# Deferred q/k transposes in `qk_proj`, and an earlier start for the `conv_out` stream

A Trainium2 kernel in Tile, reviewed for correctness before it was run.

## The reference

~~~python
import math
import jax, jax.numpy as jnp
from jax import lax
import numpy as np
D_MODEL = 1024
BATCH = 1
SEQ = 1024
DEPTH = 1
MIX_WIDTH = D_MODEL
ATTN_WIDTH = MIX_WIDTH // 2
CONV_WIDTH = MIX_WIDTH - ATTN_WIDTH
DIFF_HEAD_DIM = 64
V_HEAD_DIM = 2 * DIFF_HEAD_DIM
N_ATTN_HEADS = ATTN_WIDTH // V_HEAD_DIM
CONV_KERNEL = 31
FFN_HIDDEN = ((-(-8 * D_MODEL // 3) + 255) // 256) * 256
PLE_DIM = 256
Q_BLOCK = 128
IN_COLS = 3 * ATTN_WIDTH + 2 * CONV_WIDTH
EPS = 1e-6
kernel_name = "hybrid_diffattn_conformer_conv_block"
def alibi_slopes(n_heads):
    return np.array([2.0 ** (-8.0 * (h + 1) / n_heads) for h in range(n_heads)], dtype=np.float32)
def rmsnorm(x, gain):
    x32 = x.astype(jnp.float32)
    y = x32 * lax.rsqrt(jnp.mean(x32 * x32, axis=-1, keepdims=True) + EPS)
    return (y * gain.astype(jnp.float32)).astype(x.dtype)
def layernorm(x, gain, bias):
    x32 = x.astype(jnp.float32)
    mu = jnp.mean(x32, axis=-1, keepdims=True)
    xc = x32 - mu
    y = xc * lax.rsqrt(jnp.mean(xc * xc, axis=-1, keepdims=True) + EPS)
    return (y * gain.astype(jnp.float32) + bias.astype(jnp.float32)).astype(x.dtype)
def diff_attention(q, k, v, lam):
    B, S = q.shape[0], q.shape[1]
    nblk = S // Q_BLOCK
    scale = DIFF_HEAD_DIM ** -0.5
    slopes = jnp.asarray(alibi_slopes(N_ATTN_HEADS))
    key_pos = jnp.arange(S, dtype=jnp.int32)
    q_blocks = jnp.moveaxis(q.reshape(B, nblk, Q_BLOCK, N_ATTN_HEADS, 2, DIFF_HEAD_DIM), 1, 0)
    starts = jnp.arange(nblk, dtype=jnp.int32) * Q_BLOCK
    def block(args):
        q_blk, start = args
        s = jnp.einsum('bqhmd,bkhmd->bhmqk', q_blk, k).astype(jnp.float32) * scale
        q_pos = start + jnp.arange(Q_BLOCK, dtype=jnp.int32)
        dist = jnp.abs(q_pos[:, None] - key_pos[None, :]).astype(jnp.float32)
        s = s - slopes[:, None, None, None] * dist
        a = jax.nn.softmax(s, axis=-1)
        w = a[:, :, 0] - lam * a[:, :, 1]
        return jnp.einsum('bhqk,bkhe->bqhe', w.astype(v.dtype), v)
    o = lax.map(block, (q_blocks, starts))
    return jnp.moveaxis(o, 0, 1).reshape(B, S, N_ATTN_HEADS, V_HEAD_DIM)
def conformer_conv(a, g, conv_w, conv_b, ln_g, ln_b):
    u = a * jax.nn.sigmoid(g)
    rhs = conv_w[:, None, :].astype(u.dtype)
    y = lax.conv_general_dilated(
        u, rhs, window_strides=(1,),
        padding=[(CONV_KERNEL // 2, CONV_KERNEL // 2)],
        dimension_numbers=('NWC', 'WIO', 'NWC'),
        feature_group_count=CONV_WIDTH) + conv_b.astype(u.dtype)
    y = layernorm(y, ln_g, ln_b)
    return jax.nn.silu(y)
def setup_inputs(seed: int = 0) -> dict:
    key = jax.random.key(seed)
    ks = jax.random.split(key, 24)
    f32 = jnp.float32
    def nrm(k, shape, scale):
        return jax.random.normal(k, shape, f32) * scale
    def gain(k, shape):
        return 1.0 + 0.05 * jax.random.normal(k, shape, f32)
    L = DEPTH
    return {
        "x": nrm(ks[0], (BATCH, SEQ, D_MODEL), 1.0),
        "p": nrm(ks[1], (DEPTH, BATCH, SEQ, PLE_DIM), 1.0),
        "attn_norm": gain(ks[2], (L, D_MODEL)),
        "w_in": nrm(ks[3], (L, D_MODEL, IN_COLS), D_MODEL ** -0.5),
        "q_norm": gain(ks[4], (L, DIFF_HEAD_DIM)),
        "k_norm": gain(ks[5], (L, DIFF_HEAD_DIM)),
        "lambda_q1": nrm(ks[6], (L, DIFF_HEAD_DIM), 0.1),
        "lambda_k1": nrm(ks[7], (L, DIFF_HEAD_DIM), 0.1),
        "lambda_q2": nrm(ks[8], (L, DIFF_HEAD_DIM), 0.1),
        "lambda_k2": nrm(ks[9], (L, DIFF_HEAD_DIM), 0.1),
        "head_norm": gain(ks[10], (L, V_HEAD_DIM)),
        "conv_w": nrm(ks[11], (L, CONV_KERNEL, CONV_WIDTH), CONV_KERNEL ** -0.5),
        "conv_b": nrm(ks[12], (L, CONV_WIDTH), 0.02),
        "conv_ln_g": gain(ks[13], (L, CONV_WIDTH)),
        "conv_ln_b": nrm(ks[14], (L, CONV_WIDTH), 0.02),
        "w_out": nrm(ks[15], (L, MIX_WIDTH, D_MODEL), MIX_WIDTH ** -0.5),
        "ffn_norm": gain(ks[16], (L, D_MODEL)),
        "w_gate": nrm(ks[17], (L, D_MODEL, FFN_HIDDEN), D_MODEL ** -0.5),
        "w_up": nrm(ks[18], (L, D_MODEL, FFN_HIDDEN), D_MODEL ** -0.5),
        "w_down": nrm(ks[19], (L, FFN_HIDDEN, D_MODEL), FFN_HIDDEN ** -0.5),
        "ple_norm": gain(ks[20], (L, D_MODEL)),
        "w_ple_gate": nrm(ks[21], (L, D_MODEL, D_MODEL), D_MODEL ** -0.5),
        "w_ple_proj": nrm(ks[22], (L, PLE_DIM, D_MODEL), PLE_DIM ** -0.5),
    }
def reference(x, p, attn_norm, w_in, q_norm, k_norm, lambda_q1, lambda_k1, lambda_q2, lambda_k2,
              head_norm, conv_w, conv_b, conv_ln_g, conv_ln_b, w_out, ffn_norm, w_gate, w_up,
              w_down, ple_norm, w_ple_gate, w_ple_proj):
    B, S = x.shape[0], x.shape[1]
    splits = [ATTN_WIDTH, 2 * ATTN_WIDTH, 3 * ATTN_WIDTH, 3 * ATTN_WIDTH + CONV_WIDTH]
    for i in range(DEPTH):
        h = rmsnorm(x, attn_norm[i])
        proj = h @ w_in[i]
        q, k, v, conv_a, conv_g = jnp.split(proj, splits, axis=-1)
        q = rmsnorm(q.reshape(B, S, N_ATTN_HEADS, 2, DIFF_HEAD_DIM), q_norm[i])
        k = rmsnorm(k.reshape(B, S, N_ATTN_HEADS, 2, DIFF_HEAD_DIM), k_norm[i])
        v = v.reshape(B, S, N_ATTN_HEADS, V_HEAD_DIM)
        lam_init = 0.8 - 0.6 * math.exp(-0.3 * i)
        lam = (jnp.exp(jnp.sum(lambda_q1[i].astype(jnp.float32) * lambda_k1[i].astype(jnp.float32)))
               - jnp.exp(jnp.sum(lambda_q2[i].astype(jnp.float32) * lambda_k2[i].astype(jnp.float32)))
               + lam_init)
        o = diff_attention(q, k, v, lam)
        o = rmsnorm(o, head_norm[i]) * (1.0 - lam_init)
        attn_out = o.reshape(B, S, ATTN_WIDTH)
        conv_out = conformer_conv(conv_a, conv_g, conv_w[i], conv_b[i], conv_ln_g[i], conv_ln_b[i])
        mix = jnp.concatenate([attn_out, conv_out], axis=-1)
        x = x + mix @ w_out[i]
        h = rmsnorm(x, ffn_norm[i])
        x = x + (jax.nn.silu(h @ w_gate[i]) * (h @ w_up[i])) @ w_down[i]
        gate = jax.nn.sigmoid(rmsnorm(x, ple_norm[i]) @ w_ple_gate[i])
        x = x + gate * (p[i] @ w_ple_proj[i])
    return x
_drawn_inputs = setup_inputs
def setup_inputs(seed=0):
    import zlib
    import numpy as np
    out = dict(_drawn_inputs(seed))
    spreads = {}
    factors = {'lambda_q1': 184.04,
     'lambda_k2': 200.0,
     'conv_b': 4.334,
     'conv_ln_g': 2.72,
     'conv_ln_b': 7.948,
     'ple_norm': 26.15,
     'q_norm': 4.344,
     'k_norm': 3.82,
     'head_norm': 2.886,
     'lambda_k1': 8.0,
     'ffn_norm': 2.883}
    for name, (base, spread) in spreads.items():
        noise = np.random.default_rng([zlib.crc32(name.encode()), seed]).standard_normal(out[name].shape)
        drawn = base * np.exp(spread * noise) if base else spread * noise
        out[name] = __import__('jax').numpy.asarray(drawn.astype(out[name].dtype))
    for name, factor in factors.items():
        out[name] = (out[name] * factor).astype(out[name].dtype)
    return out
~~~

## The kernel before

This version passed the check below.

Parts that the change does not touch are left out, as marked.

~~~python
import math
from contextlib import ExitStack, contextmanager
import concourse.bass as bass
import concourse.tile as tile
from concourse import mybir
from concourse._compat import with_exitstack
F32 = mybir.dt.float32
F32R = mybir.dt.float32r
BF16 = mybir.dt.bfloat16
AF = mybir.ActivationFunctionType
ALU = mybir.AluOpType
AX = mybir.AxisListType
PSUM = bass.MemoryType.PSUM
DRAM = bass.MemoryType.DRAM
P = 128
S = 1024
D = 1024
NT = S // P
KT = D // P
HID = 2816
NHID = HID // P
NH = 4
HD = 64
CW = 512
NCT = CW // P
TAPS = 31
PAD = TAPS // 2
PLE = 256
EPS = 1e-6
LAM_INIT = 0.8 - 0.6 * math.exp(-0.3 * 0)
VSCALE = 2.0 ** -10
SLOPES = [2.0 ** (-8.0 * (h + 1) / NH) for h in range(NH)]
NB = 16
CDELAY = 400
NVF = 4
ND = [23, 17, 17, 18]
OTB = 2
FSTART = 0
HNT = (0, 3)
NVL = 2
MV = (0, 0)
WV = (1, 3)
AVD = 80
QB = 2
FDELAY = 1000
@with_exitstack
def hybrid_block(ctx: ExitStack, tc: tile.TileContext, I, out):
    nc = tc.nc
    dma = nc.sync.dma_start
    const = ctx.enter_context(tc.tile_pool(name="const", bufs=1))
    dram = ctx.enter_context(tc.tile_pool(name="dram", bufs=1, space=DRAM))
    def f32(ap):
        return ap.bitcast(F32)
    def psum_pool(name):
        return tc.tile_pool(name=name, bufs=1, space=PSUM, reuse_waits="tile")
    def sb_pool(name, side=None):
        return tc.tile_pool(name=name, bufs=1, side=side, reuse_waits="tile")
    def split(h, l, src, eng_h=None, eng_l=None):
        if eng_h is None:
            nc.scalar.copy(h, src)
        else:
            eng_h.tensor_copy(h, src)
        (eng_l or nc.vector).tensor_sub(l, src, f32(h))
    def mm3(ps, lh, ll, rh, rl, first, last, more=False):
        nc.tensor.matmul(ps, lh, rh, start=first, stop=False, skip_group_check=more)
        nc.tensor.matmul(ps, lh, rl, start=False, stop=False, skip_group_check=more)
        nc.tensor.matmul(ps, ll, rh, start=False, stop=last, skip_group_check=more)
    @contextmanager
    def later(n):
        keep = tc.cur_priority
# ... lines 71 to 73 left out
    qh_d = [dram.tile([NH * P, 512], F32R, name=f"qh_d{c}") for c in range(2)]
    ql_d = [dram.tile([NH * P, 512], F32R, name=f"ql_d{c}") for c in range(2)]
    kh_d = dram.tile([NH * P, S], F32R, name="kh_d")
    kl_d = dram.tile([NH * P, S], F32R, name="kl_d")
    vh_d = dram.tile([S, CW], F32R, name="vh_d")
    vl_d = dram.tile([S, CW], F32R, name="vl_d")
    part_d = dram.tile([S, D], F32, name="part_d")
    pj_d = [dram.tile([P, 512], F32, name=f"pj_d{i}") for i in range(2 * NT)]
    bias_d = dram.tile([(NH + 1) * NB, S], F32R, name="bias_d")
    ident = const.tile([P, P], F32, name="ident")
    mhalf = const.tile([P, 1], F32, name="mhalf")
    nc.gpsimd.memset(mhalf, -0.5)
    def rstd_of(ms, n, pool, name):
        r = pool.tile([P, n], F32, name=name + "_r", tag="st_r", bufs=4)
        nc.vector.tensor_scalar_add(ms, ms, EPS)
        nc.gpsimd.tensor_tensor(r, ms, mhalf[:, 0:1].broadcast_to([P, n]), ALU.pow)
        return r
    def norm_transpose(xt, gain, t, hT, lT, pool, name, xn, tps=None):
        ss = pool.tile([P, 1], F32, name=name + "_ss", tag="nss", bufs=3)
        nc.scalar.activation(xn, xt, AF.Square, scale=D ** -0.5, accum_out=ss)
        r = rstd_of(ss, 1, pool, name)
        nc.vector.scalar_tensor_tensor(xn, xt, r, gain, ALU.mult, ALU.mult)
        half, tt = t // 4, t % 4
        for g in range(2):
            tp = (tps or tp_tile)(f"{name}_tp{g}")
            for k in range(4):
                kt = 4 * g + k
                nc.tensor.transpose(tp[:, k, :], xn[:, kt * P:(kt + 1) * P], ident)
            ts_ = slice(tt * P, (tt + 1) * P)
            split(hT[half][g][:, :, ts_], lT[half][g][:, :, ts_], tp)
    def load_w(rawp, hlp, raw_src, shape, name, nraw, nhl, eng_l=None):
        raw = rawp.tile(shape, F32, name=name + "_raw", tag="raw", bufs=nraw)
        dma(raw, raw_src)
        h = hlp.tile(shape, F32R, name=name + "_h", tag="whl", bufs=nhl)
        l = hlp.tile(shape, F32R, name=name + "_l", tag="whl", bufs=nhl)
        split(h, l, raw, None, eng_l)
        return h, l
    def w_set(rawp, hlps, src, c0, name, nraw, eng_l=None):
        res = {}
        def load(g, eng_l=eng_l):
# ... lines 114 to 123 left out
    def mm_tile(name):
        i = mmn[0] = (mmn[0] + 1) % mmn[1]
        if i < 2:
            return ps1.tile([P, 512], F32, name=name, tag=f"mm{i}", bufs=1)
        return psB.tile([P, 512], F32, name=name, tag=("av", "fl")[i - 2], bufs=1)
    lnn = [3, None]
    def ln_tile(name):
        i = lnn[0] = (lnn[0] + 1) % 4
        if i == 0:
            lnn[1] = ps1.tile([P, 2, 4, P], F32, name=name, tag="acc", bufs=1)
        if i < 2:
            return lnn[1][:, i]
        return psB.tile([P, 4, P], F32, name=name, tag=("av", "fl")[i - 2], bufs=1)
    def tp_tile(name):
        return psB.tile([P, 4, P], F32, name=name, tag="tp", bufs=2)
    es1 = ExitStack()
    nat = es1.enter_context(sb_pool("nat"))
    p1m = es1.enter_context(sb_pool("p1m"))
    rp1 = es1.enter_context(sb_pool("rp1"))
    hp = [None, es1.enter_context(sb_pool("hp1"))]
    wq = [es1.enter_context(sb_pool(f"wq{i}")) for i in range(4)]
    cv = es1.enter_context(sb_pool("cv"))
# ... lines 146 to 150 left out
    gain1 = p1g.tile([P, D], F32, name="gain1")
    hT = [[hp[i].tile([P, 4, 512], F32R, name=f"hT{i}{g}") for g in range(2)] for i in range(2)]
    lT = [[hp[i].tile([P, 4, 512], F32R, name=f"lT{i}{g}") for g in range(2)] for i in range(2)]
    x = I["x"][0]
    w_in = I["w_in"][0].rearrange("(k p) c -> p k c", p=P)
    def proj_tok(ps, t, ws):
        half, tt = t // 4, t % 4
        a = slice(tt * P, (tt + 1) * P)
        for k in range(KT):
            wh, wl = ws(k)
            mm3(ps, hT[half][k // 4][:, k % 4, a], lT[half][k // 4][:, k % 4, a], wh, wl, k == 0, k == KT - 1)
    wv_load, wv = w_set(rp1, [(wq[i], 2) for i in (0, 1, 2, 3)], w_in, 2 * CW, "wv", 3, nc.gpsimd)
    def v_tile(t, wv):
        ps = mm_tile(f"pv{t}")
        proj_tok(ps, t, wv)
        vh = nat.tile([P, CW], F32R, name=f"vh{t}", tag="nat", bufs=6)
        vl = nat.tile([P, CW], F32R, name=f"vl{t}", tag="nat", bufs=6)
        nc.scalar.activation(vh, ps, AF.Copy, scale=VSCALE)
        nc.vector.scalar_tensor_tensor(vl, ps, VSCALE, f32(vh), ALU.mult, ALU.subtract)
        dma(f32(vh_d[t * P:(t + 1) * P, :]), f32(vh))
        dma(f32(vl_d[t * P:(t + 1) * P, :]), f32(vl))
# ... lines 172 to 174 left out
    def pj_load(nms, i):
        raws = [rp1.tile([P, 2, 512], F32, name=f"{nm}{i}_raw", tag="raw", bufs=3) for nm in nms]
        for nm in nms:
            pq[nm, i] = [p0.tile([P, 2, 512], F32R, name=f"{nm}{i}_{w}") for w in "hl"]
        for k in range(2):
            for nm, raw in zip(nms, raws):
                h, l = pq[nm, i]
                dma(raw[:, k, :], {"p": pT, "w": wpp}[nm][:, k, i * 512:(i + 1) * 512])
                split(h[:, k, :], l[:, k, :], raw[:, k, :])
    def pj_tile(i):
        ch, t = i // NT, i % NT
        (ph, pl), (wh, wl) = pq["p", t // 4], pq["w", ch]
        a = slice(t % 4 * P, (t % 4 + 1) * P)
        ps = mm_tile(f"pj{i}")
        for k in range(2):
            mm3(ps, ph[:, k, a], pl[:, k, a], wh[:, k, :], wl[:, k, :], k == 0, k == 1)
        pj = nat.tile([P, CW], F32, name=f"pjs{i}", tag="nat", bufs=6)
        if i % 2:
            nc.scalar.copy(pj, ps)
        else:
            nc.vector.tensor_copy(pj, ps)
        dma(pj_d[i], pj)
    pj_load("pw", 0)
    for t in range(NT):
        xt = cvy.tile([P, D], F32, name=f"x{t}", tag="y", bufs=4)
# ... lines 200 to 209 left out
        xn = cv.tile([P, D], F32, name=f"xn{t}", tag="pr", bufs=4)
        norm_transpose(xt, gain1, t, hT, lT, p1m, f"n1_{t}", xn)
        for i in range(4):
            if t < 4:
                pj_tile(4 * t + i)
        if t >= NT - NVF:
            v_tile(t - (NT - NVF), wv)
    es0.close()
    wq += [es1b.enter_context(sb_pool(f"wq{i}")) for i in (4, 5)]
    cu = es1b.enter_context(sb_pool("cu"))
    vec = cu.tile([16, P], F32, name="vec", tag="sg", bufs=2)
# ... lines 221 to 224 left out
    for i, n in ((13, "q_norm"), (14, "k_norm")):
        for m in range(2):
            dma(vec[i:i + 1, m * HD:(m + 1) * HD], I[n])
    dma(vec[15:16, :], I["head_norm"])
    cwt = cu.tile([TAPS, CW], F32, name="cwt", tag="sg", bufs=2)
    dma(cwt, I["conv_w"][0])
    vtp = tp_tile("vtp")
    nc.tensor.transpose(vtp[:, 0, 0:16], vec, ident[:16, :16])
    cols = const.tile([P, 16], F32, name="cols")
    nc.vector.tensor_copy(cols, vtp[:, 0, 0:16])
    ctp = tp_tile("ctp")
    for j in range(NCT):
        nc.tensor.transpose(ctp[:, j, 0:TAPS], cwt[:, j * P:(j + 1) * P], ident[:TAPS, :TAPS])
    cw = cv.tile([P, NCT, TAPS], F32, name="cw")
    nc.vector.tensor_copy(cw, ctp[:, :, 0:TAPS])
    convb, lng, lnb, hng = cols[:, 0:4], cols[:, 4:8], cols[:, 8:12], cols[:, 12:13]
    qg = const.tile([P, 1], F32, name="qg")
    nc.vector.tensor_scalar_mul(qg, cols[:, 13:14], HD ** -0.5)
    kg = cols[:, 14:15]
    lamt = cu.tile([P, 4, HD], F32, name="lamt", tag="sg", bufs=2)
    for i, n in enumerate(("lambda_q1", "lambda_k1", "lambda_q2", "lambda_k2")):
        dma(lamt[:, i, :], I[n].to_broadcast([P, HD]))
    lamp = cu.tile([P, 2, HD], F32, name="lamp", tag="sg", bufs=2)
    for i in range(2):
        nc.vector.tensor_mul(lamp[:, i, :], lamt[:, 2 * i, :], lamt[:, 2 * i + 1, :])
    lams = const.tile([P, 2], F32, name="lams")
    nc.vector.tensor_reduce(lams, lamp, AX.X, ALU.add)
    lame = const.tile([P, 2], F32, name="lame")
    nc.scalar.activation(lame, lams, AF.Exp)
    neglam = const.tile([P, 1], F32, name="neglam")
    nc.vector.tensor_sub(neglam, lame[:, 1:2], lame[:, 0:1])
    nc.vector.tensor_scalar_add(neglam, neglam, -LAM_INIT)
    bt = cv.tile([(NH + 1) * NB, S], F32, name="bt", tag="pr", bufs=4)
    dma(bt, I["c_bias"])
    btr = cv.tile([(NH + 1) * NB, S], F32R, name="btr", tag="pr", bufs=4)
    nc.vector.tensor_copy(btr, bt)
    dma(f32(bias_d), f32(btr))
    dist = cu.tile([P, P], F32, name="dist", tag="sg", bufs=2)
    dma(dist, I["c_dist"])
    identb = const.tile([P, P], BF16, name="identb")
    nc.vector.tensor_copy(identb, ident)
    distb = const.tile([P, NH, P], BF16, name="distb")
# ... lines 267 to 269 left out
    def conv_tile(j, ndve, delay):
        ca, cg = 3 * CW + j * P, 4 * CW + j * P
        wa = load_w(rp1, wq[(4, 0, 2, 4)[j]], w_in[:, :, ca:ca + P], [P, KT, P], f"wa{j}", 3, 2, nc.gpsimd)
        wg = load_w(rp1, wq[(5, 1, 3, 5)[j]], w_in[:, :, cg:cg + P], [P, KT, P], f"wg{j}", 3, 2, nc.gpsimd)
        u = cu.tile([P, S + 2 * PAD], F32, name=f"u{j}", tag="u", bufs=3)
        nc.gpsimd.memset(u[:, 0:PAD], 0.0)
        nc.gpsimd.memset(u[:, PAD + S:], 0.0)
        for half in range(2):
            pa = mm_tile(f"pa{j}{half}")
            pg = mm_tile(f"pg{j}{half}")
            for ps, (wh, wl) in ((pg, wg), (pa, wa)):
                for k in range(KT):
                    mm3(ps, wh[:, k, :], wl[:, k, :], hT[half][k // 4][:, k % 4, :], lT[half][k // 4][:, k % 4, :],
                        k == 0, k == KT - 1)
            sg = cu.tile([P, 512], F32, name=f"sg{j}{half}", tag="sg", bufs=2)
            nc.scalar.activation(sg, pg, AF.Sigmoid)
            nc.vector.tensor_mul(u[:, PAD + half * 512:PAD + (half + 1) * 512], pa, sg)
        y = cvy.tile([P, S], F32, name=f"y{j}", tag="y", bufs=4)
        ys.append(y)
        y2 = cv.tile([P, S], F32, name=f"z{j}", tag="pr", bufs=4)
        with later(delay):
            nc.scalar.activation(y2, u[:, 0:S], AF.Identity, scale=cw[:, j, 0:1], bias=convb[:, j:j + 1])
            nd, np_ = list(range(1, ndve + 1)), list(range(ndve + 1, TAPS))
            k0 = nd[0]
            acc = ps1.tile([P, S], F32, name=f"acc{j}", tag="acc", bufs=1)
            nc.vector.tensor_scalar_mul(acc, u[:, k0:k0 + S], cw[:, j, k0:k0 + 1])
            for i in range(1, max(len(nd), len(np_) + 1)):
                if i < len(nd):
                    k = nd[i]
                    nc.vector.scalar_tensor_tensor(acc, u[:, k:k + S], cw[:, j, k:k + 1], acc, ALU.mult, ALU.add)
                if i <= len(np_):
                    k = np_[i - 1]
                    pr = cv.tile([P, S], F32, name=f"pr{j}_{k}", tag="pr", bufs=4)
                    nc.scalar.activation(pr, u[:, k:k + S], AF.Copy, scale=cw[:, j, k:k + 1])
                    nc.gpsimd.tensor_add(y2, y2, pr)
            nc.vector.tensor_add(y, acc, y2)
    def qk_proj(nm, c0, g, hd, ld, slots):
        load, ws = w_set(rp1, [(wq[i], 2) for i in slots], w_in, c0, "w" + nm, 3, nc.vector)
        for i in range(4):
            load(i)
        for t in range(NT):
            ps = mm_tile(f"p{nm}{t}")
            proj_tok(ps, t, ws)
            qn = p1m.tile([P, 8, HD], F32, name=f"n{nm}{t}", tag="sq", bufs=7)
            nc.scalar.copy(qn.rearrange("p a b -> p (a b)"), ps)
            sq = p1m.tile([P, 512], F32, name=f"sq{nm}{t}", tag="sq", bufs=7)
            nc.scalar.activation(sq, ps, AF.Square, scale=HD ** -0.5)
            ss = p1m.tile([P, 8], F32, name=f"ss{nm}{t}", tag="qss", bufs=4)
            nc.vector.tensor_reduce(ss, sq.rearrange("p (a b) -> p a b", b=HD), AX.X, ALU.add)
            r = rstd_of(ss, 8, p1m, f"r{nm}{t}")
            nc.vector.tensor_mul(qn, qn, r.unsqueeze(2).broadcast_to([P, 8, HD]))
            tp = tp_tile(f"t{nm}{t}")
            for h in range(NH):
                nc.tensor.transpose(tp[:, h, :], qn[:, 2 * h:2 * h + 2, :], ident)
            qh = nat.tile([P, NH, P], F32R, name=f"{nm}h{t}", tag="nat", bufs=6)
            ql = nat.tile([P, NH, P], F32R, name=f"{nm}l{t}", tag="nat", bufs=6)
            nc.scalar.activation(qh, tp, AF.Copy, scale=g)
            nc.vector.scalar_tensor_tensor(ql, tp, g, f32(qh), ALU.mult, ALU.subtract)
            for dst, src in ((hd, qh), (ld, ql)):
                c0 = t * P % dst[0].shape[1]
                dma(f32(dst[t // 4][:, c0:c0 + P]).rearrange("(h p) s -> p h s", p=P), f32(src))
    def conv_ln():
        yns = []
        for t in range(NT):
            if t % 2 == 0:
                ynp = cv.tile([P, 2, CW], F32, name=f"yn{t}", tag="pr", bufs=4)
            tp = ln_tile(f"ytp{t}")
            for j in range(NCT):
                nc.tensor.transpose(tp[:, j, :], ys[j][:, t * P:(t + 1) * P], ident)
            yn = ynp[:, t % 2, :]
            nc.scalar.copy(yn, tp.rearrange("p a b -> p (a b)"))
            yns.append(yn)
        for t in range(NT):
            yn = yns[t]
            st = cv.tile([P, 6], F32, name=f"yst{t}", tag="yst", bufs=2)
            nc.vector.bn_stats(st, yn)
            mv = cv.tile([P, 2], F32, name=f"ymv{t}", tag="ymv", bufs=4)
            nc.vector.bn_aggr(mv, st)
            r = rstd_of(mv[:, 1:2], 1, cv, f"yr{t}")
            nc.vector.tensor_scalar(yn, yn, mv[:, 0:1], r, ALU.subtract, ALU.mult)
        for half in range(2):
            for j in range(NCT):
                tp = ln_tile(f"ytb{half}{j}")
                for tt in range(4):
                    nc.tensor.transpose(tp[:, tt, :], yns[4 * half + tt][:, j * P:(j + 1) * P], ident)
                nc.scalar.activation(ys[j][:, half * 512:(half + 1) * 512], tp.rearrange("p a b -> p (a b)"), AF.Silu,
                                     scale=lng[:, j:j + 1], bias=lnb[:, j:j + 1])
    for j in range(NCT):
        conv_tile(j, ND[j], CDELAY)
    wv_load, wv = w_set(rp1, [(wq[i], 2) for i in (0, 1, 2, 3)], w_in, 2 * CW, "wv2", 3, nc.gpsimd)
    for i in range(4):
        wv_load(i)
    for t in range(NVF, NT):
        v_tile(t, wv)
    qk_proj("k", CW, kg, [kh_d, kh_d], [kl_d, kl_d], (4, 5, 0, 1))
# ... lines 365 to 368 left out
    def act_set(pool, name):
        r = [[None, None], [None, None]]
        for i in range(2):
            for w in range(2):
                r[w][i] = pool.tile([P, 4, 512], F32R, name=f"{name}{'hl'[w]}{i}", tag="act", bufs=4)
        return r
    mC = act_set(mcp, "mC")
    for half in range(2):
        for j in range(NCT):
            split(mC[0][half][:, j, :], mC[1][half][:, j, :], ys[j][:, half * 512:(half + 1) * 512],
                  nc.vector, (nc.gpsimd, nc.vector)[MV[half]])
    w_out = I["w_out"][0].rearrange("(k p) c -> p k c", p=P)
    woc = []
    def conv_w(ch, pool, bufs, tag):
        cs = slice(ch * 512, (ch + 1) * 512)
        woc.clear()
        for g in range(2):
            wh = cvy.tile([P, 2, 512], F32R, name=f"wch{ch}{g}", tag="y", bufs=4)
            wl = cvy.tile([P, 2, 512], F32R, name=f"wcl{ch}{g}", tag="y", bufs=4)
            for k in range(2):
                raw = pool.tile([P, 512], F32, name=f"wcr{ch}{g}{k}", tag=tag, bufs=bufs)
                dma(raw, w_out[:, NH + 2 * g + k, cs])
                split(wh[:, k, :], wl[:, k, :], raw, None, (nc.gpsimd, nc.vector)[ch == 0 and 2 * g + k in WV])
            woc.append((wh, wl))
    def conv_out(i):
        ch, t = i // NT, i % NT
        cs = slice(ch * 512, (ch + 1) * 512)
        if t == 0 and ch == 1:
            conv_w(1, otp, 2, "pt")
        pt = otp.tile([P, 512], F32, name=f"pt{ch}{t}", tag="pt", bufs=2)
        dma(pt, x[t * P:(t + 1) * P, cs])
        ps = psB.tile([P, 512], F32, name=f"pc{ch}{t}", tag="fl", bufs=1)
        a = slice(t % 4 * P, (t % 4 + 1) * P)
        for k in range(NCT):
            wh, wl = woc[k // 2]
            mm3(ps, mC[0][t // 4][:, k, a], mC[1][t // 4][:, k, a], wh[:, k % 2, :], wl[:, k % 2, :],
                k == 0, k == NCT - 1)
        nc.vector.tensor_add(pt, pt, ps)
        dma(part_d[t * P:(t + 1) * P, cs], pt)
    mmn[1] = QB
    qk_proj("q", 0, qg, qh_d, ql_d, (2, 3, 0, 1))
    conv_w(0, rp1, 3, "raw")
    es1.close()
    ps1.release()
    map_ = mixes.enter_context(sb_pool("map"))
    ps2 = psum_pool("ps2").__enter__()
    es2 = ExitStack()
    hk, hv, qp = [None, None], [None, None], [None, None]
    otp = es2.enter_context(sb_pool("otp"))
    a2 = es2.enter_context(sb_pool("a2"))
    wtp = es2.enter_context(sb_pool("wtp"))
# ... lines 420 to 427 left out
    def head_norm(h, c, av, c1):
        ot = otp.tile([P, 512], F32, name=f"ot{h}{c}", tag="ot", bufs=OTB)
        nc.scalar.copy(ot, av)
        hn = tp_tile(f"hn{h}{c}")
        for tt in range(4):
            nc.tensor.transpose(hn[:, tt, :], ot[:, tt * P:(tt + 1) * P], ident)
        on = otp.tile([P, 4, P], F32, name=f"on{h}{c}", tag="ot", bufs=OTB)
        nc.scalar.copy(on, hn)
        ss = a2.tile([P, 4], F32, name=f"hss{h}{c}", tag="hss", bufs=2)
        for tt in range(4):
            junk = a2.tile([P, P], BF16, name=f"hj{h}{c}{tt}", tag="hj", bufs=1)
            nc.scalar.activation(junk, on[:, tt, :], AF.Square, scale=c1[:, tt:tt + 1], accum_out=ss[:, tt:tt + 1])
        nc.vector.tensor_scalar_add(ss, ss, EPS)
        sc = a2.tile([P, 4], F32, name=f"hsc{h}{c}", tag="hsc", bufs=2)
        nc.gpsimd.tensor_tensor(sc, ss, mhalf.broadcast_to([P, 4]), ALU.pow)
        nc.vector.scalar_tensor_tensor(sc, sc, (1.0 - LAM_INIT) * P ** 0.5, c1, ALU.mult, ALU.mult)
        nc.vector.tensor_mul(on, on, sc.unsqueeze(2).broadcast_to([P, 4, P]))
        yield
        hb = tp_tile(f"hb{h}{c}")
        for tt in range(4):
            nc.tensor.transpose(hb[:, tt, :], on[:, tt, :], ident)
        hbf = hb.rearrange("p a b -> p (a b)")
        nc.scalar.activation(mA[0][c][:, h, :], hbf, AF.Copy, scale=hng)
        nc.vector.scalar_tensor_tensor(mA[1][c][:, h, :], hbf, hng, f32(mA[0][c][:, h, :]), ALU.mult, ALU.subtract)
    pend = []
    for h in range(NH):
        ka = hk[h % 2].tile([P, 2, S], F32R, name=f"ka{h}", tag="ka")
        kb = hk[h % 2].tile([HD + NB, 2, S], F32R, name=f"kb{h}", tag="kb")
        khs = f32(kh_d[h * P:(h + 1) * P, :]).rearrange("(m d) s -> d m s", m=2)
        kls = f32(kl_d[h * P:(h + 1) * P, :]).rearrange("(m d) s -> d m s", m=2)
        dma(f32(ka[0:HD]), khs)
        dma(f32(ka[HD:P]), kls)
        dma(f32(kb[0:HD]), khs)
        for m in range(2):
            dma(f32(kb[HD:HD + NB, m, :]), f32(bias_d[NH * NB:(NH + 1) * NB, :]))
        vh = hv[h % 2].tile([P, NT, P], F32R, name=f"avh{h}", tag="avh")
        vl = hv[h % 2].tile([P, NT, P], F32R, name=f"avl{h}", tag="avl")
        for c in range(2):
            cs = slice(c * 512, (c + 1) * 512)
            qa = qp[c].tile([P, 2, 512], F32R, name=f"qa{h}{c}", tag="qa")
            qb = qp[c].tile([HD + NB, 2, 512], F32R, name=f"qb{h}{c}", tag="qb")
            qhs = f32(qh_d[c][h * P:(h + 1) * P, :]).rearrange("(m d) s -> d m s", m=2)
            qls = f32(ql_d[c][h * P:(h + 1) * P, :]).rearrange("(m d) s -> d m s", m=2)
            dma(f32(qa[0:HD]), qhs)
            dma(f32(qa[HD:P]), qhs)
            dma(f32(qb[0:HD]), qls)
            for m in range(2):
                dma(f32(qb[HD:HD + NB, m, :]), f32(bias_d[h * NB:(h + 1) * NB, cs]))
            if c == 0:
                for dst, src in ((vh, vh_d), (vl, vl_d)):
                    dma(f32(dst), f32(src[:, h * P:(h + 1) * P]).rearrange("(t p) e -> p t e", p=P))
            r0 = a2.tile([P, 4], F32, name=f"r0{h}{c}", tag="r0", bufs=2)
            for pr_ in range(2):
                wth = wtp.tile([P, NT, 2 * P], F32R, name=f"wth{h}{c}{pr_}", tag="wth", bufs=2)
                wtl = wtp.tile([P, NT, 2 * P], F32R, name=f"wtl{h}{c}{pr_}", tag="wtl", bufs=2)
                for ti in range(2):
# ... lines 484 to 487 left out
                    for m in range(2):
                        sp = ps2.tile([P, S], F32, name=f"s{h}{t}{m}", tag="S", bufs=2)
                        for kc in range(2):
                            o = sp[:, kc * 512:(kc + 1) * 512]
                            diag = t // 4 == kc
                            nc.tensor.matmul(o, qa[:, m, ts_], ka[:, m, kc * 512:(kc + 1) * 512], start=True, stop=False)
                            nc.tensor.matmul(o, qb[:, m, ts_], kb[:, m, kc * 512:(kc + 1) * 512], start=False, stop=not diag)
                            if diag:
                                s_mm = nc.tensor.matmul(sp[:, t * P:(t + 1) * P], identb, distb[:, h, :], start=False, stop=True)
                        nm = a2.tile([P, 1], F32, name=f"nm{h}{t}{m}", tag="nm", bufs=6)
                        nc.vector.tensor_reduce(nm, sp, AX.X, ALU.max, negate=True)
                        e = ep.tile([P, S], F32, name=f"e{h}{t}{m}", tag=f"e{m}", bufs=3 - m)
                        s = a2.tile([P, 1], F32, name=f"sm{h}{t}{m}", tag="sm", bufs=8)
                        nc.scalar.activation(e, sp, AF.Exp, bias=nm, accum_out=s)
                        es.append(e)
                        sums.append(s)
                    nc.vector.reciprocal(r0[:, tt:tt + 1], sums[0])
                    rs1 = a2.tile([P, 1], F32, name=f"rs{h}{t}", tag="rs", bufs=4)
                    nc.vector.reciprocal(rs1, sums[1])
                    cf = a2.tile([P, 1], F32, name=f"cf{h}{t}", tag="cf", bufs=4)
# ... lines 508 to 510 left out
                    for g in range(2):
                        tp = tp_tile(f"wt{h}{t}{g}")
                        for k in range(4):
                            kt = 4 * g + k
                            nc.tensor.transpose(tp[:, k, :], es[0][:, kt * P:(kt + 1) * P], ident)
                        a = slice(ti * P, (ti + 1) * P)
                        split(wth[:, 4 * g:4 * g + 4, a], wtl[:, 4 * g:4 * g + 4, a], tp)
                    if pend and tt in HNT:
                        next(pend[0], None)
                fi = h * 4 + c * 2 + pr_ - FSTART
                if fi >= 0:
                    n = 16 - fi if h * 4 + c * 2 + pr_ == 15 else 1
                    with tc.issue_after(s_mm.ins), later(FDELAY):
                        for i in range(fi, fi + n):
                            conv_out(i)
                if pr_ == 0:
                    av = psB.tile([P, 512], F32, name=f"av{h}{c}", tag="av", bufs=1)
                o = av[:, pr_ * 2 * P:(pr_ + 1) * 2 * P]
                with later(AVD):
                    for kt in range(NT):
                        mm3(o, vh[:, kt, :], vl[:, kt, :], wth[:, kt, :], wtl[:, kt, :], kt == 0, kt == NT - 1)
            c1 = a2.tile([P, 4], F32, name=f"c1{h}{c}", tag="c1", bufs=2)
            nc.vector.tensor_scalar_mul(c1, r0, P ** -0.5 / VSCALE)
# ... lines 534 to 540 left out
    def bank(name, shape=(P, 512), n=None):
        if n is None:
            n = bankn[0] = (bankn[0] + 1) % 8
        if n < 4:
            return ps3.tile(list(shape), F32, name=name, tag=f"m{n}", bufs=1)
        if n < 6:
            return psB.tile(list(shape), F32, name=name, tag=("av", "fl")[n - 4], bufs=1)
        return psB.tile(list(shape), F32, name=name, tag="tp", bufs=2)
# ... lines 549 to 554 left out
    x1_d = [dram.tile([P, D], F32, name=f"x1_d{t}") for t in range(NT)]
    NPR = NHID // 2
    ga_d = [[dram.tile([P, 512], F32, name=f"ga_d{i}_{p}") for p in range(NPR)] for i in range(7)]
    tg_d = [[dram.tile([P, 512], F32, name=f"tg_d{i}_{k}") for k in range(4)] for i in range(4)]
    wb_d = [[dram.tile([P, 512], F32, name=f"wb_d{i}_{p}") for p in range(NPR)] for i in range(4)]
# ... lines 560 to 565 left out
    def xnorm(xt, gain, xn, pool, name):
        ss = pool.tile([P, 1], F32, name=name + "_ss", tag="nss", bufs=3)
        nc.scalar.activation(xn, xt, AF.Square, scale=D ** -0.5, accum_out=ss)
        r = rstd_of(ss, 1, pool, name)
        nc.vector.scalar_tensor_tensor(xn, xt, r, gain, ALU.mult, ALU.mult)
    def tsplit(src, hl, tt, name):
        tp = tbank(name)
        for k in range(4):
            nc.tensor.transpose(tp[:, k, :], src[:, k * P:(k + 1) * P], ident)
        ts_ = slice(tt * P, (tt + 1) * P)
        split(hl[0][:, :, ts_], hl[1][:, :, ts_], tp)
    gain2 = sp3.tile([P, D], F32, name="gain2", tag="gain", bufs=1)
    dma(gain2, I["ffn_norm"].to_broadcast([P, D]))
    wsets = [w_set(raws, [(whl, 8)] * 2, w_out, ch * 512, f"wo{ch}", 4) for ch in range(2)]
    for load, ws in wsets:
        for g in range(2):
            load(g)
    def op_pair(pool, name, tag, bufs):
        return [pool.tile([P, 4, 512], F32R, name=name + w, tag=tag, bufs=bufs) for w in "hl"]
    B = {n: op_pair(mcp, n, "act", 4) for n in ("B11", "B21")}
    B |= {n: op_pair(bx, n, "bx", 6) for n in ("T2", "T1", "B22")}
    xns = []
    for t in range(NT):
        half, tt = t // 4, t % 4
        a = slice(tt * P, (tt + 1) * P)
        x1 = raws.tile([P, D], F32, name=f"x1_{t}", tag="raw", bufs=4)
        dma(x1, part_d[t * P:(t + 1) * P, :])
        for ch in range(2):
            cs = slice(ch * 512, (ch + 1) * 512)
            ps = mbank(f"po{ch}{t}")
            for k in range(NH):
                wh, wl = wsets[ch][1](k)
                mm3(ps, mA[0][half][:, k, a], mA[1][half][:, k, a], wh, wl, k == 0, k == NH - 1)
            nc.vector.tensor_add(x1[:, cs], ps, x1[:, cs])
        dma(x1_d[t], x1)
        if half == 0:
            xn = cvy.tile([P, D], F32, name=f"n2_{t}_xn", tag="y", bufs=4)
            xns.append(xn)
        else:
            xn = sp3.tile([P, D], F32, name=f"n2_{t}_xn", tag="xin", bufs=2)
        xnorm(x1, gain2, xn, sp3, f"n2_{t}")
        lo, hi = xn[:, 0:512], xn[:, 512:D]
        if half == 0:
            tsplit(lo, B["B11"], tt, f"b11_{t}")
            tsplit(hi, B["B21"], tt, f"b21_{t}")
# ... lines 611 to 615 left out
        t2 = sp3.tile([P, 512], F32, name=f"t2_{t}", tag="t2", bufs=2)
# ... lines 617 to 632 left out
    V = nc.vector
    def tmp(name, tag, bufs=1):
        return tm.tile([P, 512], F32, name=name, tag=tag, bufs=bufs)
    for p in range(NPR):
        def blk(i, k):
            r = raws.tile([P, 2, 4, P], F32, name=f"wr{p}{i}{k}", tag="raw", bufs=4)
# ... lines 639 to 642 left out
        def sop(src, name):
            h = whl.tile([P, 2, 4, P], F32R, name=f"{name}h{p}", tag="whl", bufs=8)
            l = whl.tile([P, 2, 4, P], F32R, name=f"{name}l{p}", tag="whl", bufs=8)
            split(h, l, src, None, nc.gpsimd if p == 0 else None)
            return h, l
        def comb(name):
            return cvy.tile([P, 2, 4, P], F32, name=f"{name}_{p}", tag="y", bufs=4)
        a11, a22, a21 = blk(0, 0), blk(1, 1), blk(1, 0)
        A = {"a11": sop(a11, "a11")}
# ... lines 652 to 663 left out
        A["a22"] = sop(a22, "a22")
        def prod(ps, a, b, w, first):
            for k in range(4):
                mm3(ps, A[a][0][:, w, k, :], A[a][1][:, w, k, :], B[b][0][:, k, :], B[b][1][:, k, :],
                    first and k == 0, k == 3, not first)
        gu = range(2)
        X = [bank(f"X{p}{w}") for w in gu]
        Y = [bank(f"Y{p}{w}") for w in gu]
# ... lines 672 to 674 left out
        for w in gu:
            prod(X[w], "a11", "B11", w, True)
            nc.scalar.copy(e1[w], X[w])
        for w in gu:
            prod(Y[w], "s2", "T2", w, True)
            V.tensor_add(aa[w], Y[w], e1[w])
        for w in gu:
            prod(X[w], "a12", "B21", w, False)
        g11 = tmp(f"g11{p}", "g11")
        nc.scalar.activation(g11, X[0], AF.Silu)
        V.tensor_mul(g11, X[1], g11)
        Z = [bank(f"Z{p}{w}") for w in gu]
# ... lines 687 to 709 left out
        d0 = raws.tile([P, D], F32, name=f"wd{p}0", tag="raw", bufs=4)
        d1 = raws.tile([P, D], F32, name=f"wd{p}1", tag="raw", bufs=4)
# ... lines 712 to 730 left out
    x1 = xp.tile([P, NT, D], F32, name="x2")
# ... lines 732 to 736 left out
    e1 = map_.tile([P, 4, 512], F32, name="de1", tag="act", bufs=4)
    aa = map_.tile([P, 4, 512], F32, name="daa", tag="act", bufs=4)
    z5 = mcp.tile([P, 4, 512], F32, name="dz5", tag="act", bufs=4)
# ... lines 740 to 743 left out
    def dprod(name, banks, ai, bsrc, first):
        for p in range(NPR):
            r = cvy.tile([P, 2, 512], F32, name=f"dr{name}{p}", tag="y", bufs=4)
# ... lines 747 to 752 left out
            h = dhl.tile([P, 2, 512], F32R, name=f"dh{name}{p}", tag="dhl", bufs=8)
            l = dhl.tile([P, 2, 512], F32R, name=f"dl{name}{p}", tag="dhl", bufs=8)
# ... lines 755 to 759 left out
    def gate_comb(k):
        d0 = rawp.tile([P, D], F32, name=f"wg{k}0", tag="raw", bufs=2)
        d1 = rawp.tile([P, D], F32, name=f"wg{k}1", tag="raw", bufs=2)
# ... lines 763 to 772 left out
    DX = [bank(f"dX{q}", n=q) for q in q4]
# ... lines 774 to 779 left out
    DZ = [bank(f"dZ{q}", n=4 + q) for q in q4]
# ... lines 781 to 783 left out
    DY = [bank(f"dY{q}", n=q) for q in q4]
# ... lines 785 to 803 left out
    gain3 = sp3.tile([P, D], F32, name="gain3", tag="gain", bufs=1)
    dma(gain3, I["ple_norm"].to_broadcast([P, D]))
    def pair(name, pool=None):
        return op_pair(pool or map_, name, "act" if pool is None else "a22", 4 if pool is None else 2)
    def block(name):
        return mcp.tile([P, 4, 512], F32, name=name, tag="act", bufs=4)
    A = {n: pair(n) for n in ("pa11", "pa12")}
    A["pa22"] = pair("pa22", ap)
    f11, f12, f21, fs1 = block("f11"), block("f12"), block("f21"), block("fs1")
    for t in range(NT):
        xn = sp3.tile([P, D], F32, name=f"n3_{t}_xn", tag="xin", bufs=2)
# ... lines 815 to 846 left out
    def gprod(name, banks, a, bsrc, first, last=False):
        ah, al = A[a]
        ws = []
        for g in range(2):
            r = cvy.tile([P, 2, 512], F32, name=f"gr{name}{g}", tag="y", bufs=4)
# ... lines 852 to 857 left out
            h = w8.tile([P, 2, 512], F32R, name=f"gh{name}{g}", tag="whl", bufs=8)
            l = w8.tile([P, 2, 512], F32R, name=f"gl{name}{g}", tag="whl", bufs=8)
# ... lines 860 to 869 left out
    def finish(o, src, t, ch):
        cs = slice(ch * 512, (ch + 1) * 512)
        pj = pl.tile([P, 512], F32, name=f"pjl{ch}{t}", tag="pj", bufs=4)
# ... lines 873 to 877 left out
    def otile(t, ch):
        return t5.tile([P, 512], F32, name=f"o{ch}{t}", tag="t512", bufs=4)
    GX = [bank(f"gX{q}", n=q) for q in q4]
    gprod("11", GX, "pa11", gblk(0, 0), True)
    e1 = [rawp.tile([P, 2, 512], F32, name=f"ge{i}", tag="raw", bufs=2) for i in range(2)]
# ... lines 883 to 889 left out
    GZ = [bank(f"gZ{q}", n=4 + q) for q in q4]
# ... lines 891 to 895 left out
    GY = [bank(f"gY{q}", n=q) for q in q4]
# ... lines 897 to 919 left out
_INS = ["x", "attn_norm", "w_in", "q_norm", "k_norm", "lambda_q1", "lambda_k1", "lambda_q2", "lambda_k2",
# ... lines 921 to 937 left out
def kernel(**inputs):
# ... lines 939 to 944 left out
    for name, a in [(n, np.ascontiguousarray(inputs[n])) for n in _INS] + [*laid.items(), *_constants().items()]:
        arrays["in_" + name] = a
        aps[name] = nc.dram_tensor("in_" + name, a.shape, mybir.dt.from_np(a.dtype), kind="ExternalInput").ap()
    out = nc.dram_tensor("out_x", (1, S, D), F32, kind="ExternalOutput").ap()
# ... lines 949 to 953 left out
~~~

## The change

The transposes of each normalised q or k tile wait on a chain through ScalarE, VectorE and GpSimd, and TensorE stalls behind that chain. The change puts each tile's transpose, split and store into a closure `turn`, queues it in `turns`, and issues it behind a later tile's projection matmuls with `tc.issue_after`. The last k tiles are turned under the q projections. The first `conv_out` group moves ahead of the attention loop, with its own `pt0` buffer, so that TensorE has work in front of the final q transposes; `FSTART = -1` shifts the rest of that stream by one.

~~~diff
--- before.py
+++ after.py
@@ -1,5 +1,6 @@
 import math
+from functools import partial
 from contextlib import ExitStack, contextmanager
 import concourse.bass as bass
 import concourse.tile as tile
 from concourse import mybir
@@ -34,9 +35,9 @@
 CDELAY = 400
 NVF = 4
 ND = [23, 17, 17, 18]
 OTB = 2
-FSTART = 0
+FSTART = -1
 HNT = (0, 3)
 NVL = 2
 MV = (0, 0)
 WV = (1, 3)
@@ -63,9 +64,9 @@
         (eng_l or nc.vector).tensor_sub(l, src, f32(h))
     def mm3(ps, lh, ll, rh, rl, first, last, more=False):
         nc.tensor.matmul(ps, lh, rh, start=first, stop=False, skip_group_check=more)
         nc.tensor.matmul(ps, lh, rl, start=False, stop=False, skip_group_check=more)
-        nc.tensor.matmul(ps, ll, rh, start=False, stop=last, skip_group_check=more)
+        return nc.tensor.matmul(ps, ll, rh, start=False, stop=last, skip_group_check=more)
     @contextmanager
     def later(n):
         keep = tc.cur_priority
         tc.cur_priority = keep + n
@@ -157,9 +158,10 @@
         half, tt = t // 4, t % 4
         a = slice(tt * P, (tt + 1) * P)
         for k in range(KT):
             wh, wl = ws(k)
-            mm3(ps, hT[half][k // 4][:, k % 4, a], lT[half][k // 4][:, k % 4, a], wh, wl, k == 0, k == KT - 1)
+            mm = mm3(ps, hT[half][k // 4][:, k % 4, a], lT[half][k // 4][:, k % 4, a], wh, wl, k == 0, k == KT - 1)
+        return mm
     wv_load, wv = w_set(rp1, [(wq[i], 2) for i in (0, 1, 2, 3)], w_in, 2 * CW, "wv", 3, nc.gpsimd)
     def v_tile(t, wv):
         ps = mm_tile(f"pv{t}")
         proj_tok(ps, t, wv)
@@ -302,23 +304,14 @@
                     pr = cv.tile([P, S], F32, name=f"pr{j}_{k}", tag="pr", bufs=4)
                     nc.scalar.activation(pr, u[:, k:k + S], AF.Copy, scale=cw[:, j, k:k + 1])
                     nc.gpsimd.tensor_add(y2, y2, pr)
             nc.vector.tensor_add(y, acc, y2)
+    turns = []
     def qk_proj(nm, c0, g, hd, ld, slots):
         load, ws = w_set(rp1, [(wq[i], 2) for i in slots], w_in, c0, "w" + nm, 3, nc.vector)
         for i in range(4):
             load(i)
-        for t in range(NT):
-            ps = mm_tile(f"p{nm}{t}")
-            proj_tok(ps, t, ws)
-            qn = p1m.tile([P, 8, HD], F32, name=f"n{nm}{t}", tag="sq", bufs=7)
-            nc.scalar.copy(qn.rearrange("p a b -> p (a b)"), ps)
-            sq = p1m.tile([P, 512], F32, name=f"sq{nm}{t}", tag="sq", bufs=7)
-            nc.scalar.activation(sq, ps, AF.Square, scale=HD ** -0.5)
-            ss = p1m.tile([P, 8], F32, name=f"ss{nm}{t}", tag="qss", bufs=4)
-            nc.vector.tensor_reduce(ss, sq.rearrange("p (a b) -> p a b", b=HD), AX.X, ALU.add)
-            r = rstd_of(ss, 8, p1m, f"r{nm}{t}")
-            nc.vector.tensor_mul(qn, qn, r.unsqueeze(2).broadcast_to([P, 8, HD]))
+        def turn(t, qn):
             tp = tp_tile(f"t{nm}{t}")
             for h in range(NH):
                 nc.tensor.transpose(tp[:, h, :], qn[:, 2 * h:2 * h + 2, :], ident)
             qh = nat.tile([P, NH, P], F32R, name=f"{nm}h{t}", tag="nat", bufs=6)
@@ -327,8 +320,23 @@
             nc.vector.scalar_tensor_tensor(ql, tp, g, f32(qh), ALU.mult, ALU.subtract)
             for dst, src in ((hd, qh), (ld, ql)):
                 c0 = t * P % dst[0].shape[1]
                 dma(f32(dst[t // 4][:, c0:c0 + P]).rearrange("(h p) s -> p h s", p=P), f32(src))
+        for t in range(NT):
+            ps = mm_tile(f"p{nm}{t}")
+            mm = proj_tok(ps, t, ws)
+            if len(turns) > (nm == "k") or turns and turns[0][0] != nm:
+                with tc.issue_after(mm.ins):
+                    turns.pop(0)[1]()
+            qn = p1m.tile([P, 8, HD], F32, name=f"n{nm}{t}", tag="sq", bufs=7)
+            nc.scalar.copy(qn.rearrange("p a b -> p (a b)"), ps)
+            sq = p1m.tile([P, 512], F32, name=f"sq{nm}{t}", tag="sq", bufs=7)
+            nc.scalar.activation(sq, ps, AF.Square, scale=HD ** -0.5)
+            ss = p1m.tile([P, 8], F32, name=f"ss{nm}{t}", tag="qss", bufs=4)
+            nc.vector.tensor_reduce(ss, sq.rearrange("p (a b) -> p a b", b=HD), AX.X, ALU.add)
+            r = rstd_of(ss, 8, p1m, f"r{nm}{t}")
+            nc.vector.tensor_mul(qn, qn, r.unsqueeze(2).broadcast_to([P, 8, HD]))
+            turns.append((nm, partial(turn, t, qn)))
     def conv_ln():
         yns = []
         for t in range(NT):
             if t % 2 == 0:
@@ -389,26 +397,33 @@
                 raw = pool.tile([P, 512], F32, name=f"wcr{ch}{g}{k}", tag=tag, bufs=bufs)
                 dma(raw, w_out[:, NH + 2 * g + k, cs])
                 split(wh[:, k, :], wl[:, k, :], raw, None, (nc.gpsimd, nc.vector)[ch == 0 and 2 * g + k in WV])
             woc.append((wh, wl))
-    def conv_out(i):
+    def conv_out(i, pt=None):
         ch, t = i // NT, i % NT
         cs = slice(ch * 512, (ch + 1) * 512)
         if t == 0 and ch == 1:
             conv_w(1, otp, 2, "pt")
-        pt = otp.tile([P, 512], F32, name=f"pt{ch}{t}", tag="pt", bufs=2)
-        dma(pt, x[t * P:(t + 1) * P, cs])
+        if pt is None:
+            pt = otp.tile([P, 512], F32, name=f"pt{ch}{t}", tag="pt", bufs=2)
+            dma(pt, x[t * P:(t + 1) * P, cs])
         ps = psB.tile([P, 512], F32, name=f"pc{ch}{t}", tag="fl", bufs=1)
         a = slice(t % 4 * P, (t % 4 + 1) * P)
         for k in range(NCT):
             wh, wl = woc[k // 2]
-            mm3(ps, mC[0][t // 4][:, k, a], mC[1][t // 4][:, k, a], wh[:, k % 2, :], wl[:, k % 2, :],
-                k == 0, k == NCT - 1)
+            mm = mm3(ps, mC[0][t // 4][:, k, a], mC[1][t // 4][:, k, a], wh[:, k % 2, :], wl[:, k % 2, :],
+                     k == 0, k == NCT - 1)
         nc.vector.tensor_add(pt, pt, ps)
         dma(part_d[t * P:(t + 1) * P, cs], pt)
+        return mm
     mmn[1] = QB
+    pt0 = p1m.tile([P, 512], F32, name="pt00", tag="pt0")
+    dma(pt0, x[0:P, 0:512])
     qk_proj("q", 0, qg, qh_d, ql_d, (2, 3, 0, 1))
     conv_w(0, rp1, 3, "raw")
+    mm = conv_out(0, pt0)
+    with tc.issue_after(mm.ins):
+        turns.pop(0)[1]()
     es1.close()
     ps1.release()
     map_ = mixes.enter_context(sb_pool("map"))
     ps2 = psum_pool("ps2").__enter__()
@@ -517,9 +532,9 @@
                         split(wth[:, 4 * g:4 * g + 4, a], wtl[:, 4 * g:4 * g + 4, a], tp)
                     if pend and tt in HNT:
                         next(pend[0], None)
                 fi = h * 4 + c * 2 + pr_ - FSTART
-                if fi >= 0:
+                if fi < 16:
                     n = 16 - fi if h * 4 + c * 2 + pr_ == 15 else 1
                     with tc.issue_after(s_mm.ins), later(FDELAY):
                         for i in range(fi, fi + n):
                             conv_out(i)
~~~

## The check

The check is the build for the chip, then a run in the instruction-level simulator with its race detector on. The run must end, and the outputs must be finite and agree with the reference within bounds. The ways it can end:

A. it passes
B. a data race: two accesses to the same memory (SBUF, PSUM or DRAM) that nothing orders, a PSUM bank conflict among them
C. a semaphore race: a wait that different increments can meet, or an increment or clear that is not ordered with a wait and can change what the wait sees
D. deadlock or hang: instructions wait on each other for ever, whether the build finds the cycle, the simulator stops, or the run times out
E. NaN or inf turns up in an output or on the way
F. wrong values: finite, but they differ from the reference by more than the check allows
G. a read of memory that was never written or still holds another tile's data, or an access out of bounds
H. the build refuses the kernel: no space, an operand or instruction that the hardware rules do not allow, or a check of the builder such as low-precision accumulation
I. the chip stops the program with an error

## The review, before the run

**The queue `turns`: counting appends and pops.** Each call of `qk_proj` appends one closure per tile, so there are 16. The test stands before the append and is an `if`, so at most one closure leaves per trip.

- Call "k": the test is `len(turns) > (nm == "k")`, so the length must exceed 1. At t=0 the length is 0 and at t=1 it is 1, and the head has the same name, so neither trip pops. Trips t=2..7 pop k0..k5. Six pops leave [k6, k7].
- Call "q": the threshold is 0. t=0 pops k6 and appends q0, and t=1 pops k7 and appends q1. t=2..7 pop q0..q5. Eight pops leave [q6, q7]. The smaller threshold never shortens the queue, because one goes out and one comes in each trip. The clause `turns[0][0] != nm` adds nothing, since the first clause is already true.
- After `conv_out(0, pt0)` there is a single `turns.pop(0)[1]()`, which runs q6.

That is 6 + 8 + 1 = 15 runs for 16 closures. The closure for q7 is never called. `turns` is a new name, so none of the unchanged lines left out can drain it.

**What q7 should have written.** With t=7, `c0 = t * P % dst[0].shape[1]` is 896 % 512 = 384. Columns 384:512 of `qh_d[1]` and `ql_d[1]`, in all 512 rows, have no writer. Each is a separate DRAM tile in a `bufs=1` pool, and no other code shown fills them.

For c=1 the attention loop loads full rows: `qhs = f32(qh_d[c][h * P:(h + 1) * P, :])`, and likewise `qls`. Tile can order a read only after writes that exist, so the loads proceed. Never-written bytes are NaN in the simulator. They reach `qa` and `qb`, then the score matmuls of t=7, the `reduce` with `ALU.max`, and `Exp`. Token rows 896..1023 become non-finite, for every head. A report at the load as an unwritten read is the near alternative. If scratch DRAM held zeros, the result would be finite but wrong.

**Other places checked.**

- `conv_out` count: `fi` runs 1..15 at loop indices 0..14 and is 16 at index 15, where `fi < 16` stops it. With the early call, all 16 blocks of `part_d` are written once. `conv_w(1, ...)` still comes at i=8, after the ch=0 groups.
- `pt0`: loaded, added to and stored before `es1.close()`. Tile orders its reuse, and `p1m` has `reuse_waits="tile"`.
- PSUM: `mmn[1] = QB` keeps q projections on mm0/mm1. `conv_out(0)` has the `fl` bank, and the turns have `tp` with two slots. No accumulation group is split by a transpose in its bank.
- Tag "sq", 7 slots: a lag of two holds three `qn` plus about two `sq`. The turn that frees an old `qn` waits only on work traced before it, so no cycle appears.
- Tag "nat", 6 slots: `qh` and `ql` are still released by their own stores.
- Closures: `partial(turn, t, qn)` binds t and qn. `g`, `hd`, `ld` and `nm` belong to each call, and `c0` is now local to `turn`.
- `issue_after(mm.ins)`: `mm3`, `proj_tok` and `conv_out` now return the last matmul, and the edge points backwards in program order.
- Numerics of the 15 turns that do run are unchanged.

**SBUF space.** The Trainium skill's SBUF page gives about 208 KiB usable per partition. A rough sum of the early phase, with p0 assumed to hold eight 4 KiB tiles and p1g 4 KiB, gives about 205 KiB before the change. `pt0` adds 2 KiB. It seems to fit, narrowly, and the pool lines left out keep a small chance of refusal.

**Least trusted place:** the single `turns.pop(0)[1]()` after `conv_out(0, pt0)`, where two closures are still queued.

A 2%, B 1%, C 1%, D 2%, E 58%, F 7%, G 22%, H 6%, I 1%

Forecast: E

## The result

The version produced NaN or inf.

~~~text
NonfiniteError: qh_d1_61 has 16384 nan elements, 25%
~~~

## The repair

A later version passed the same check. Against the failing version:

~~~diff
--- before.py
+++ after.py
@@ -318,30 +318,31 @@
             ql = nat.tile([P, NH, P], F32R, name=f"{nm}l{t}", tag="nat", bufs=6)
             nc.scalar.activation(qh, tp, AF.Copy, scale=g)
             nc.vector.scalar_tensor_tensor(ql, tp, g, f32(qh), ALU.mult, ALU.subtract)
             for dst, src in ((hd, qh), (ld, ql)):
                 c0 = t * P % dst[0].shape[1]
                 dma(f32(dst[t // 4][:, c0:c0 + P]).rearrange("(h p) s -> p h s", p=P), f32(src))
         for t in range(NT):
             ps = mm_tile(f"p{nm}{t}")
             mm = proj_tok(ps, t, ws)
-            if len(turns) > (nm == "k") or turns and turns[0][0] != nm:
-                with tc.issue_after(mm.ins):
-                    turns.pop(0)[1]()
+            keep = 1 if nm == "k" or t == 0 else 0
+            with tc.issue_after(mm.ins):
+                while len(turns) > keep:
+                    turns.pop(0)()
             qn = p1m.tile([P, 8, HD], F32, name=f"n{nm}{t}", tag="sq", bufs=7)
             nc.scalar.copy(qn.rearrange("p a b -> p (a b)"), ps)
             sq = p1m.tile([P, 512], F32, name=f"sq{nm}{t}", tag="sq", bufs=7)
             nc.scalar.activation(sq, ps, AF.Square, scale=HD ** -0.5)
             ss = p1m.tile([P, 8], F32, name=f"ss{nm}{t}", tag="qss", bufs=4)
             nc.vector.tensor_reduce(ss, sq.rearrange("p (a b) -> p a b", b=HD), AX.X, ALU.add)
             r = rstd_of(ss, 8, p1m, f"r{nm}{t}")
             nc.vector.tensor_mul(qn, qn, r.unsqueeze(2).broadcast_to([P, 8, HD]))
-            turns.append((nm, partial(turn, t, qn)))
+            turns.append(partial(turn, t, qn))
     def conv_ln():
         yns = []
         for t in range(NT):
             if t % 2 == 0:
                 ynp = cv.tile([P, 2, CW], F32, name=f"yn{t}", tag="pr", bufs=4)
             tp = ln_tile(f"ytp{t}")
             for j in range(NCT):
                 nc.tensor.transpose(tp[:, j, :], ys[j][:, t * P:(t + 1) * P], ident)
             yn = ynp[:, t % 2, :]
@@ -416,19 +417,19 @@
         dma(part_d[t * P:(t + 1) * P, cs], pt)
         return mm
     mmn[1] = QB
     pt0 = p1m.tile([P, 512], F32, name="pt00", tag="pt0")
     dma(pt0, x[0:P, 0:512])
     qk_proj("q", 0, qg, qh_d, ql_d, (2, 3, 0, 1))
     conv_w(0, rp1, 3, "raw")
     mm = conv_out(0, pt0)
     with tc.issue_after(mm.ins):
-        turns.pop(0)[1]()
+        turns.pop(0)()
     es1.close()
     ps1.release()
     map_ = mixes.enter_context(sb_pool("map"))
     ps2 = psum_pool("ps2").__enter__()
     es2 = ExitStack()
     hk, hv, qp = [None, None], [None, None], [None, None]
     otp = es2.enter_context(sb_pool("otp"))
     a2 = es2.enter_context(sb_pool("a2"))
     wtp = es2.enter_context(sb_pool("wtp"))
~~~

## Why

The fault is a queue that is one entry short of drained. `qk_proj` appends one closure per tile with `turns.append((nm, partial(turn, t, qn)))`. It removes at most one per trip, under `if len(turns) > (nm == "k") or turns and turns[0][0] != nm:`, which is tested before the append.

- Call "k": the length is 0 at t=0 and 1 at t=1, so neither trip pops. Trips 2..7 pop k0..k5. The queue is left as [k6, k7].
- Call "q": the threshold drops to 0, but each trip still pops one and appends one. t=0 pops k6, t=1 pops k7, and t=2..7 pop q0..q5. The queue is left as [q6, q7].
- After `conv_out(0, pt0)` a single `turns.pop(0)[1]()` runs q6.

That makes 15 runs for 16 closures, and q7 is never called.

For t=7, `c0 = t * P % dst[0].shape[1]` is 896 % 512 = 384, and `dst[t // 4]` is `qh_d[1]` or `ql_d[1]`. Columns 384:512 of both tiles therefore have no writer. The simulator's fill for unwritten memory is NaN.

The message fits by arithmetic. The whole of `qh_d[1]` is 512 × 512 = 262144 elements, and a quarter of that would be 65536. The tool counts 16384 as 25%, which implies 65536 elements looked at. That is the 128 × 512 slice of one head, as in `qhs = f32(qh_d[c][h * P:(h + 1) * P, :])` with c = 1. The NaN part is 128 rows × 128 columns = 16384. In code order the `qhs` loads stand before the load of `qls`, so a report on `qh_d1` ahead of `ql_d` agrees.

The repair replaces the test and the single pop in the loop:

`keep = 1 if nm == "k" or t == 0 else 0`
`while len(turns) > keep:`

Call "k" behaves as before and leaves [k6, k7]. In call "q", t=0 pops k6 and appends q0. At t=1, with `keep` 0, the `while` pops k7 and then q0, and the lag falls from two to one. Trips 2..7 pop q1..q6. Only q7 remains, and the single pop after `conv_out(0, pt0)` runs it. The count is 6 + 1 + 2 + 6 + 1 = 16. Every column of `qh_d[1]` and `ql_d[1]` now has a writer, so this is a cure and not a silenced check. The version with it passed.

Dropping `nm` from the queued tuple, and with it the `[1]` at both pops, is tidying, because the new test no longer looks at the name. The shift of `FSTART`, the buffer `pt0`, the return values of `mm3` and `proj_tok`, and the `issue_after` call behind `conv_out(0, pt0)` are the same in the failing and the repaired version, so they did not cause this failure.

The evidence does not settle which head's slice was reported, nor what the `_61` in the name stands for. What the scores and the output would have held downstream is not run. Draining the queue in full after `conv_out(0, pt0)`, for instance with `while turns:`, should also supply the missing writes. That form is not run.

## On a chip

Yes, it would do harm: nothing writes columns 384:512 of `qh_d[1]` and `ql_d[1]`, so the attention for tokens 896..1023 would be computed from whatever bytes that DRAM held, and nothing would make the result right. This rests on the code; what unwritten DRAM holds on a chip is not shown, so the wrong values might be finite there.

## The review in hindsight

The review was right in cause and letter. The step that decided it was counting appends against pops over both calls ("That is 6 + 8 + 1 = 15 runs for 16 closures"). It then carried the missing closure, t=7, through `c0` to the exact DRAM columns. Its remark that the smaller threshold "never shortens the queue, because one goes out and one comes in each trip" is the point the repair turns on: the `while` lets one trip of the "q" call take out two.

The review followed the NaN on into the scores and `Exp`. The run reported it earlier, on the `qh_d` slice itself. That falls between its main account and its "near alternative" of a report at the load. Its place of least trust, the single pop after `conv_out(0, pt0)`, is where the shortage shows. The repair kept one pop there and changed the loop instead, and either place can balance the count.

## What to carry to other kernels

When work is deferred into a queue at build time, count appends and removals over every call and trip, and say by name which entries remain after the last drain. Lowering a threshold does not shorten a queue when each trip removes at most one entry and adds one; a `while`, or an extra drain at the end, can. A closure that never runs leaves no instruction behind, so no dependency on its write holds back the reader of the memory it should have written; check that every column the consumer loads has a writer.
